# A change to a kernel

A Trainium2 kernel in raw Bass. Each change is traced through the code before it is run; then its result is given, and at the end why.

## The inputs

From the reference program:

~~~python
D_MODEL = 1024
BATCH = 1
SEQ = 512
DEPTH = 1
MIX_WIDTH = D_MODEL
CONV_WIDTH = MIX_WIDTH // 2
CONV_GROUPS = 8
CONV_K = 3
HGRN_WIDTH = MIX_WIDTH - CONV_WIDTH
HGRN_HEAD_DIM = 128
HGRN_HEADS = HGRN_WIDTH // HGRN_HEAD_DIM
CHUNK = 64
IN_COLS = 3 * CONV_WIDTH + 4 * HGRN_WIDTH
N_MEM = 256
MEM_HEADS = 4
MEM_HEAD_DIM = D_MODEL // MEM_HEADS
PEER_HEADS = 8
PEER_N_KEYS = 128
PEER_N_EXPERTS = PEER_N_KEYS * PEER_N_KEYS
PEER_DK = 128
PEER_TOPK = 16
PEER_BLOCK = 128
EPS = 1e-6
kernel_name = "hymba_conv_hgrn2_memxattn_peer"
_drawn_inputs = setup_inputs
def setup_inputs(seed: int = 0) -> dict:
    key = jax.random.key(seed)
    ks = jax.random.split(key, 24)
    f32 = jnp.float32
    L, D = DEPTH, D_MODEL
    def nrm(k, shape, scale):
        return jax.random.normal(k, shape, f32) * scale
    def gain(k, shape):
        return 1.0 + 0.02 * jax.random.normal(k, shape, f32)
    return {
        "x": jax.random.normal(ks[0], (BATCH, SEQ, D), f32),
        "mem": jax.random.normal(ks[1], (BATCH, N_MEM, D), f32),
        "mix_norm_w": gain(ks[2], (L, D)),
        "w_in": nrm(ks[3], (L, D, IN_COLS), D ** -0.5),
        "conv_w": nrm(ks[4], (L, CONV_K, CONV_WIDTH), CONV_K ** -0.5),
        "conv_norm_w": gain(ks[5], (L, CONV_WIDTH)),
        "hgrn_lb_logits": 0.1 * jax.random.normal(ks[6], (L + 1, HGRN_WIDTH), f32),
        "hgrn_norm_w": gain(ks[7], (L, HGRN_WIDTH)),
        "w_out": nrm(ks[8], (L, MIX_WIDTH, D), MIX_WIDTH ** -0.5),
        "xattn_norm_w": gain(ks[9], (L, D)),
        "mem_norm_w": gain(ks[10], (L, D)),
        "wq_mem": nrm(ks[11], (L, D, D), D ** -0.5),
        "wkv_mem": nrm(ks[12], (L, D, 2 * D), D ** -0.5),
        "wo_mem": nrm(ks[13], (L, D, D), D ** -0.5),
        "ffn_norm_w": gain(ks[14], (L, D)),
        "peer_w_query": nrm(ks[15], (L, D, PEER_HEADS * 2 * PEER_DK), D ** -0.5),
        "peer_sub_keys": nrm(ks[16], (L, PEER_HEADS, 2, PEER_N_KEYS, PEER_DK), PEER_DK ** -0.5),
        "peer_down": nrm(ks[17], (L, PEER_N_EXPERTS, D), D ** -0.5),
        "peer_up": nrm(ks[18], (L, PEER_N_EXPERTS, D), 0.5),
        "final_norm_w": gain(ks[19], (D,)),
    }
def setup_inputs(seed=0):
    import zlib
    import numpy as np
    out = dict(_drawn_inputs(seed))
    spreads = {}
    factors = {'hgrn_lb_logits': 4.178,
     'hgrn_norm_w': 3.102,
     'xattn_norm_w': 6.272,
     'mem_norm_w': 5.1,
     'final_norm_w': 8.062,
     'ffn_norm_w': 7.712}
    for name, (base, spread) in spreads.items():
        noise = np.random.default_rng([zlib.crc32(name.encode()), seed]).standard_normal(out[name].shape)
        drawn = base * np.exp(spread * noise) if base else spread * noise
        out[name] = __import__('jax').numpy.asarray(drawn.astype(out[name].dtype))
    for name, factor in factors.items():
        out[name] = (out[name] * factor).astype(out[name].dtype)
    return out
~~~

## The kernel

This version passes the check below. Parts that the changes do not touch are left out, as marked.

~~~python
from contextlib import ExitStack
import concourse.bass as bass
from concourse import mybir
F32 = mybir.dt.float32
F32R = mybir.dt.float32r
BF16 = mybir.dt.bfloat16
U32 = mybir.dt.uint32
ALU = mybir.AluOpType
ACT = mybir.ActivationFunctionType
AX_X = mybir.AxisListType.X
P = 128
D = 1024
KC = D // P
SEQ = 512
NT = SEQ // P
# ... lines 16 to 21 left out
NCH = SEQ // CH
MH = 4
DH = D // MH
PH = 8
NK = 128
TK = 16
NEG = -3.0e38
EPS = 1e-6
RING = 4
# ... lines 31 to 35 left out
DT = NT - 1
DN = DT * P
TILES_LAST = (ST, 0, 1, 2)
CHOSEN = (DT - 1,) + tuple(range(DT - 1))
EXP_AT = (16, 32, 52)
TURN_AT = (20, 40, 60)
AHEAD = TURN_AT[-1]
TB = 8
STEPS = DN // TB
HOTS = 3
PER_GROUP = 6
GROUPS = STEPS // PER_GROUP
DURING = AHEAD + PER_GROUP * GROUPS
DCH = DN // CH
# ... lines 50 to 52 left out
PIECES_AT = (1, 1, 1, 1, 1, 1, 2, 0)
SLOTS = PH * TK
RING_A, RING_B, RING_C = 7, 4, 8
RING_U = 8
EDGE = 32
PARTS = P // EDGE
EDGE_SLOTS = SLOTS // PARTS
# ... lines 60 to 71 stand in the diff
UPPER = 0xFFFF0000
FIRST_GATHER = 0
KEEP = 16
SPILL = NK - KEEP
def row_stream():
    stream, own, edge = [], 0, 0
    for k in range(ROWS):
        if edge < EDGE_SLOTS and k >= FIRST_EDGE:
            stream.append((True, edge))
            edge += 1
        else:
            stream.append((False, own))
# ... lines 84 to 90 stand in the diff
    ctx = ExitStack()
    with ctx:
        def sem(name):
            return ctx.enter_context(nc.semaphore(name))
        KB = 256
        with ExitStack() as over:
            def aliased(name, kb, shape, now):
                if kb > now:
                    over.enter_context(nc.sbuf_tensor(f"pad{kb}", [P, (kb - now) * KB], F32))
# ... lines 100 to 102 left out
            hT_half = [aliased("hT_high", 60, [KC, SEQ], 60), aliased("hT_low", 76, [KC, SEQ], 76)]
            wgt_half = [aliased("wgt_high", 121, [4, DN], 92), aliased("wgt_low", 127, [4, DN], 127)]
# ... lines 105 to 109 left out
        with ExitStack() as over:
            pT_half, qT_half, KT_half, Vm_half = [None] * 2, [None] * 2, [None] * 2, [None] * 2
            pT_half[1] = aliased("attn_p_low", 92, [2, MT, SEQ], 0)
            qT_half[0] = aliased("attn_q_high", 108, [KC, SEQ], 100)
            pT_half[0] = aliased("attn_p_high", 132, [2, MT, SEQ], 124)
            qT_half[1] = aliased("attn_q_low", 140, [KC, SEQ], 140)
# ... lines 116 to 119 left out
        kept = ctx.enter_context(nc.sbuf_tensor("kept", [P, 44 * KB], F32))
        under_w = ctx.enter_context(nc.sbuf_tensor("under_w", [P, 16 * KB], F32))
        arena = ctx.enter_context(nc.sbuf_tensor("arena", [P, int(147.5 * KB)], F32))
        psum = ctx.enter_context(nc.psum_tensor("psum", [P, 8, 512], F32))
        def at(kb, n, *dims):
            where, kb = (kept, kb) if kb < 44 else (under_w, kb - 44) if kb < 60 else (arena, kb - 60)
            a = where[:, int(kb * KB):int(kb * KB) + n]
            if len(dims) == 2:
                return a.rearrange("p (a b) -> p a b", a=dims[0])
            if len(dims) == 3:
                return a.rearrange("p (a b c) -> p a b c", a=dims[0], b=dims[1])
            return a
        x = at(0, NT * D, NT, D)
        vec = at(16, NV)
        ident = at(16.5, P)
# ... lines 135 to 147 left out
        ring = at(28, RING * D, RING, D)
        hn = at(92, NT * D, NT, D)
        proj = at(108, 24 * SEQ, 24, SEQ)
# ... lines 151 to 155 left out
        kk = at(92, HH * SEQ, HH, SEQ)
        G = at(100, HH * SEQ, HH, SEQ)
        expN = at(164, HH * SEQ, HH, SEQ)
        aT = at(172, HH * SEQ, HH, SEQ)
        keN = at(180, HH * SEQ, HH, SEQ)
        S = at(92, HH * NCH * P, HH, NCH, P)
        sq, rinv = expN, pF
        reset = at(204, SEQ)
        prob = at(124, 2 * NT * NM, 2, NT, NM)
        qpT = at(108, 16 * DN, 16, DN)
# ... lines 166 to 169 left out
        class TopK:
            def __init__(self, lists, small, rows):
# ... lines 172 to 178 left out
                self.quot = at(small + 4, 2 * PH * TK, 2, PH, TK)
                self.taken = at(small + 5, PH * TK // 2).bitcast(BF16).rearrange("p (h k) -> p h k", h=PH)
                self.posf = at(small + 2, PH * TK).bitcast(BF16).rearrange("p (q m r) -> p q m r", q=2, r=2)
                self.ebest = at(small + 5.5, PH * TK, PH, TK)
                self.hk = at(small + 6, rows * P, rows, P)
        dense_k, sparse_k = TopK(108, 124, 5), TopK(184, 92, 2)
        hk = dense_k.hk
        esum = at(27.75, 16)
        hkT = at(132.5, 5 * DN // 2).bitcast(BF16).rearrange("p (a n r) -> p a n r", a=5, r=2)
        hid = [at(138, DE), at(204, DE)]
# ... lines 189 to 201 stand in the diff
        pieces = gate_ps.bitcast(BF16).rearrange("p (n q r) -> p n q r", q=3, r=2)
        gate_f, gate_r = psum[:, 1, 256:256 + P], psum[:, 1, 384:384 + P]
        topf = psum[:, 1, 0:16 * TK]
        PAIRS = TB // 2
        hot_j = at(92, HOTS * TB * P // 2).bitcast(BF16).rearrange("p (s n j r) -> p s n j r", s=HOTS, n=PAIRS, r=2)
        hot_g = at(98, HOTS * 3 * TB * P // 2).bitcast(BF16)\
            .rearrange("p (s n q i r) -> p s n q i r", s=HOTS, q=3, n=PAIRS, r=2)
        hot_i = at(205.5, TB * P // 2).bitcast(BF16).rearrange("p (n i r) -> p n i r", n=PAIRS, r=2)
        stage = at(140, 2 * P * CH, 2, P, CH)
        hid_ones = [at(156, 10 * DN, 10, DN), at(133, 3 * DN, 3, DN)] + [at(kb, DN, 1, DN) for kb in (114, 205.5, 138)]
        hid_kept = [at(kb, DN) for kb in [156 + 1.5 * j for j in range(10)] + [133, 134.5, 136, 114, 205.5, 138]]
        uraw = at(76, RING_U * D, RING_U, D)
        wraw = at(108, 4 * DN, 4, DN)
        gates = [at(kb, FAR * GT * CH, FAR, GT * CH) for kb in (116, 45, 50, 55)]
        hidr = at(60, 4 * DN, 4, DN)
# ... lines 217 to 226 left out
        dot_done, gel3_ready, sparse_added = sem("dot_done"), sem("gel3_ready"), sem("sparse_added")
# ... lines 228 to 237 left out
        ffnn = Norm("ffn", x, hn, hT_half, DT, V_FFN, 12, (4, 5, 6, 7))
# ... lines 239 to 261 left out
        best_ready, e_ready, hk_ready, hk_tr, hkT_out = (
            sem(n) for n in ("best_ready", "e_ready", "hk_ready", "hk_tr", "hkT_out"))
        hot_ready, gate_done, gate_out = (sem(n) for n in ("hot_ready", "gate_done", "gate_out"))
# ... lines 265 to 273 left out
        edge_moved, edge_ones = sem("edge_moved"), sem("edge_ones")
        dve_step, act_step, pool_step = sem("dve_step"), sem("act_step"), sem("pool_step")
# ... lines 276 to 295 left out
        def _(sp):
            def load_block(b, s):
                sp.dma_start(ring[:, s, :], front_w[bass.ds(b, 1)].rearrange("b p n -> (b p) n")).then_inc(wt[s], 16)
            def load_down(i, s):
                sp.dma_start(ring[:, s, :], down_in[bass.ds(i, 1)].rearrange("b p n -> (b p) n")).then_inc(wt[s], 16)
# ... lines 301 to 326 left out
            for g in range(4):
# ... lines 328 to 331 left out
                if g == 0:
                    sp.wait_ge(gate_done, 2 * STEPS)
# ... lines 334 to 336 left out
                if g == 3:
                    for s in range(2):
                        sp.wait_ge(stored[s], 16 * PIECES * ((FAR + 1 - s) // 2))
                    sp.wait_ge(dot_done, ROWS)
# ... lines 341 to 362 left out
            with sp.Fori(0, NK // 16 - 2) as r:
# ... lines 364 to 380 left out
        def _(pool):
# ... lines 382 to 384 left out
            step(nc.gpsimd.memset(ident, 0.0))
            nc.gpsimd.affine_select(out=ident, in_=ident, compare_op=ALU.not_equal, fill=1.0, base=0,
# ... lines 387 to 396 left out
            def low(b, s):
                pool.wait_ge(high_ready, b + 1)
                nc.gpsimd.tensor_tensor(w_low[:, s, :], ring[:, s, :], w_hi[:, s, :].bitcast(F32),
                                        ALU.subtract).then_inc(low_ready, 1)
            nc.gpsimd.memset(aT, 0.0).then_inc(consts, 1)
            def kv_low_part(n):
                pool.wait_ge(kv_high, n + 1)
                high, raw, lo = kv_part(n)
                nc.gpsimd.tensor_tensor(lo, raw, high.bitcast(F32), ALU.subtract).then_inc(kv_low, 1)
            with pool.Fori(0, 10) as r:
                for s in range(4):
                    low(r * 4 + s, s)
            for b in range(40, 56):
# ... lines 410 to 412 left out
                elif b >= 54:
                    kv_low_part(b - 54 + 6)
            with pool.Fori(14, FRONT // 4) as r:
                for s in range(4):
                    low(r * 4 + s, s)
            def down_row(k):
                if k < DOTS_A:
                    slot, landed, ring, ahead = k % RING_A, ld_a, rows_a, RING_A
                else:
                    slot, landed, ring, ahead = (k - DOTS_A) % RING_B, ld_b, rows_b, RING_B
                if k - ahead >= (0 if k < DOTS_A else DOTS_A):
                    pool.wait_ge(dot_done, k - ahead + 1)
                edge, j = STREAM[k]
                if edge and j == 0:
                    pool.wait_ge(edge_moved, 2 * 16 * PARTS)
                nc.gpsimd.indirect_dma_start(ring[slot], None, down_rows, bass.IndirectOffsetOnAxis(
                    (edge_idx if edge else idx3)[:, j:j + 1].bitcast(U32), 0))\
                    .then_inc(landed[slot], 16)
            k = 0
            for i in range(AHEAD + 2):
# ... lines 433 to 438 left out
                if i == FIRST_GATHER + 1:
                    while k < RING_A:
                        if k == 5:
                            pool.wait_ge(pk_done, KS + 4 * DT)
                        down_row(k)
                        k += 1
# ... lines 445 to 452 stand in the diff
            for i in range(AHEAD + 2, NK):
                low(FRONT + i, i % 4)
                for _ in range(DOTS_STEP[i - AHEAD] if i < DURING else DOTS_END[i - DURING] if i - DURING < len(DOTS_END) else ROWS):
                    if k < ROWS:
                        down_row(k)
                        k += 1
            assert k == ROWS
            up_rows = up_in.rearrange("b p n -> (b p) n")
            for k in range(SLOTS):
                if k < RING:
                    pool.wait_ge(block_used, USED + NK - RING + k + 1)
                elif k == RING:
# ... lines 465 to 471 left out
                nc.gpsimd.indirect_dma_start(rows_c[k % RING_C], None, up_rows,
                                             bass.IndirectOffsetOnAxis(idx3[:, k:k + 1].bitcast(U32), 0))\
                    .then_inc(ld_c[k % RING_C], 16)
        @block.scalar
        def _(act):
# ... lines 477 to 479 left out
            act.sem_inc(gate_out, 3)
# ... lines 481 to 500 left out
            def high(b, s, landed):
                act.wait_ge(wt[s], landed)
                nc.scalar.activation(w_hi[:, s, :], ring[:, s, :], ACT.Copy).then_inc(high_ready, 1)
# ... lines 504 to 593 left out
            nc.scalar.activation(junk[:, SEQ:2 * SEQ], junk[:, 0:SEQ], ACT.Exp, scale=-0.5).then_inc(conv_root, 1)
# ... lines 595 to 657 left out
            act.dma_start(ffn_row, ffn_in.to_broadcast([P, D])).then_inc(ld_last, 16)
# ... lines 659 to 669 left out
            for t in range(1, DT):
                act.wait_ge(x_added_to, MIXED + NT + t + 2)
                square(ffnn, t)
            root(ffnn, 0, DT)
            act.wait_ge(ffns.ready, KC)
            nc.scalar.activation(hT_half[0][:, :, DN:SEQ], hT_s, ACT.Copy).then_inc(ffns.high, 1)
# ... lines 676 to 682 left out
            def query_out(n):
# ... lines 684 to 687 left out
                ins = nc.scalar.activation(qpT[:, j, :], psum[:, bank, 0:DN], ACT.Copy)
                if n < 16 - RAW:
                    ins = nc.scalar.activation(qpT_s[:, j, :], psum[:, bank, DN:SEQ], ACT.Copy)
# ... lines 691 to 703 left out
            for c in range(4 * DT):
# ... lines 705 to 708 left out
                g = KEY_ORDER[c // DT]
                nc.scalar.activation(score[:, c % DT, g * 512:(g + 1) * 512], psum[:, PB[c], :], ACT.Copy)\
# ... lines 711 to 714 left out
            def early(i, s, landed, used, slot_free, done, first=False):
# ... lines 716 to 721 left out
                nc.scalar.activation(hid[s % 2], psum[:, 4 + s % 2, 0:DE], ACT.Gelu).then_inc(gelu_out, 1)
# ... lines 723 to 725 left out
            def early_at(i):
                early(i, i % 4, 16 * ((USED + i + 2) // 4 + 1), USED + i + 1, 16 * (i // 2) if i > 1 else None, i + 3, i == 0)
            def early_tiles(i0, i1):
                with act.Fori(i0 // 4, i1 // 4) as r:
# ... lines 730 to 732 left out
            for i in range(4):
                early_at(i)
            for q in range(PARTS):
                early_at(4 + q)
                act.dma_start(edge_h[q * EDGE:(q + 1) * EDGE], hn[E0:P, DT - 1, :].rearrange("p (k n) -> p k n", k=KC))\
                    .then_inc(edge_moved, 16)
            def turned_out(t):
                here = slice(t * P // 2, (t + 1) * P // 2)
                nc.scalar.activation(hkT[:, 0:4, here, :], psum[:, 0, :].rearrange("p (a n r) -> p a n r", a=4, r=2), ACT.Copy)\
                    .then_inc(hkT_out, 1)
                nc.scalar.activation(hkT[:, 4, here, :], psum[:, 2, 0:P].rearrange("p (n r) -> p n r", r=2), ACT.Copy)\
                    .then_inc(hkT_out, 1)
            for n in range(DT):
                early_tiles((4 + PARTS, TURN_AT[0], TURN_AT[1])[n], EXP_AT[n])
                act.wait_ge(best_ready, n + 2)
                nc.scalar.activation(dense_k.ebest, dense_k.ebest, ACT.Exp).then_inc(e_ready, 1)
                if n == 0:
                    early_at(EXP_AT[0])
                    for q in range(PARTS):
                        if q < 3:
                            early_at(EXP_AT[0] + 1 + q)
                        if q == 0:
                            act.wait_ge(idx_ready, 2)
                        act.dma_start(edge_idx[q * EDGE:(q + 1) * EDGE, :],
                                      idx_last[E0:P, q * EDGE_SLOTS:(q + 1) * EDGE_SLOTS]).then_inc(edge_moved, 16)
                elif n == 1:
                    early_tiles(EXP_AT[n], TURN_AT[n])
                    act.wait_ge(hk_tr, 1)
# ... lines 761 to 778 stand in the diff
                              stage[:, c % 2, q * rows:(q + 1) * rows, :].rearrange("p i n -> p (i n)"))\
# ... lines 780 to 786 stand in the diff
                    act.wait_ge(gate_done, m + 1)
                    nc.scalar.activation(
                        stage[:, c % 2, :, m % 16 * 4:(m % 16 + 1) * 4],
                        psum[:, m % 3, :].rearrange("p (n i) -> p i n", n=4), ACT.Copy).then_inc(gate_out, 1)
                if c:
                    if k == 0:
                        act.wait_ge(gate_out, 2 * n + 3)
# ... lines 794 to 797 left out
            for j in range(KEEP):
# ... lines 799 to 807 left out
                nc.scalar.activation(hid_kept[j][:, 0:DE], psum[:, 4 + i % 2, 0:DE], ACT.Gelu).then_inc(gelu_out, 1)
                if i == NK - 4:
                    act.wait_ge(dot_done, ROWS)
                    high_up(0, 0, 16)
                    weight_high(0, 0)
                if i == NK - 3:
                    act.wait_ge(dot_done, ROWS)
                    nc.scalar.activation(gel3, dot3, ACT.Gelu).then_inc(gel3_ready, 1)
# ... lines 816 to 825 left out
            with act.Fori(1, NK // RING_U) as r:
# ... lines 827 to 831 left out
            for n, t in enumerate(TILES_LAST):
                if t == ST:
                    act.wait_ge(sparse_added, SLOTS)
                elif n < NT - 1:
# ... lines 836 to 849 left out
        def _(dve):
            step = Steps(dve, dve_step)
            def norm_rows(u):
                whole = 2 if u.tiles == NT else u.tiles
                dve.wait_ge(u.root, 1)
                for t in range(whole):
                    nc.vector.tensor_scalar(u.dst[:, t, :], u.src[:, t, :], rs[:, u.col + t:u.col + t + 1], None, ALU.mult)\
                        .then_inc(u.h, 1)
                if whole < u.tiles:
                    dve.wait_ge(u.root, 2)
                    for c in (slice(0, D // 2), slice(D // 2, D)) if u is not mixn else (slice(0, D),):
                        for t in range(whole, u.tiles):
                            nc.vector.tensor_scalar(u.dst[:, t, c], u.src[:, t, c], rs[:, u.col + t:u.col + t + 1], None,
                                                    ALU.mult).then_inc(u.h, 1)
            def norm_gain(u):
                for k in range(KC):
                    dve.wait_ge(u.high, k + 1)
                    nc.vector.scalar_tensor_tensor(u.hT[1][:, k, 0:u.tiles * P], psum[:, u.banks[k % 4], 0:u.tiles * P],
                                                   vec[:, u.gain + k:u.gain + k + 1], u.hT[0][:, k, 0:u.tiles * P].bitcast(F32),
                                                   ALU.mult, ALU.subtract).then_inc(u.ready, 1)
# ... lines 870 to 874 left out
            step(nc.vector.tensor_tensor(lbm[:, 4:8], l0, lbm[:, 0:4], ALU.subtract))
            nc.vector.tensor_tensor(lbm[:, 8:12], l1, lbm[:, 0:4], ALU.subtract).then_inc(lb_step, 1)
            dve.wait_ge(lb_step, 2)
            step(nc.vector.tensor_tensor(lbm[:, 12:16], lbm[:, 4:8], lbm[:, 8:12], ALU.add))
            step(nc.vector.reciprocal(lbm[:, 16:20], lbm[:, 12:16]))
            step(nc.vector.tensor_tensor(lb, lbm[:, 4:8], lbm[:, 16:20], ALU.mult))
            step(nc.vector.tensor_scalar(oml, lb, -1.0, 1.0, ALU.mult, ALU.add))
            norm_rows(memn)
            for h in range(HH):
                dve.wait_ge(bank_free, 4 + h + 1)
                step(nc.vector.tensor_scalar(pF[:, h, :], pF[:, h, :], oml[:, h:h + 1], lb[:, h:h + 1],
                                             ALU.mult, ALU.add))
                nc.vector.tensor_scalar(kk[:, h, :], pF[:, h, :], -1.0, 1.0, ALU.mult, ALU.add).then_inc(fg_ready, 1)
# ... lines 888 to 897 left out
            nc.vector.tensor_tensor(Gc, gend.rearrange("p (c t) -> p c t", t=1).to_broadcast([P, HH * NCH, CH]), Gc,
                                    ALU.subtract).then_inc(G_ready, 1)
# ... lines 900 to 903 left out
            nc.vector.tensor_tensor(G, kk, G, ALU.mult).then_inc(qk_ready, 1)
            dve.wait_ge(bank_free, 16)
            def conv(c):
# ... lines 907 to 913 left out
                nc.vector.tensor_tensor(y, y, pB[:, c, :], ALU.mult).then_inc(conv_y, 1)
# ... lines 915 to 931 left out
            for h in range(HH):
                dve.wait_ge(a_done, h + 1)
                nc.vector.copy_predicated(
                    aT[:, h, :].rearrange("p (t c) -> p t c", c=P),
                    causal.bitcast(U32).rearrange("p (a c) -> p a c", a=1).to_broadcast([P, NT, P]),
# ... lines 937 to 941 left out
            for h in range(HH):
                dve.wait_ge(o_root, h + 1)
                step(nc.vector.scalar_tensor_tensor(rinv[:, h, :], rinv[:, h, :], vec[:, V_HGRN + h:V_HGRN + h + 1],
                                                    pG[:, h, :], ALU.mult, ALU.mult))
                step.put(nc.vector.tensor_tensor(rinv[:, h, :], rinv[:, h, :], psum[:, 4 + h, :], ALU.mult))
# ... lines 947 to 952 left out
            for c in range(CC + 1):
                if c < CC:
                    nc.vector.scalar_tensor_tensor(pB[:, c, :], pV[:, c, :], vec[:, V_CONV + c:V_CONV + c + 1],
                                                   junk[:, SEQ:2 * SEQ], ALU.mult, ALU.mult).then_inc(conv_y, 1)
                if c:
                    dve.wait_ge(conv_y, CC + c)
                    dve.wait_ge(y_high, c)
                    nc.vector.tensor_tensor(hT_half[1][:, c - 1, :], pB[:, c - 1, :], hT_half[0][:, c - 1, :].bitcast(F32),
                                            ALU.subtract).then_inc(y_ready, 1)
            def residual(done, hf, t, n):
                dve.wait_ge(product_done, done + (2 + n if hf else 1))
                nc.vector.tensor_tensor(x[:, t, hf * 512:(hf + 1) * 512], x[:, t, hf * 512:(hf + 1) * 512],
                                        psum[:, 4 * hf + t, :], ALU.add).then_inc(x_added_to, 1)
# ... lines 966 to 970 left out
            def score_max(h):
# ... lines 972 to 976 left out
                nc.vector.tensor_scalar(nmx[:, o:o + NT], mx[:, o:o + NT], -DH ** -0.5, None, ALU.mult).then_inc(sc_max, 1)
            def probabilities(h):
# ... lines 979 to 981 left out
                for t in range(NT):
                    nc.vector.tensor_scalar(prob[:, h % 2, t, :], prob[:, h % 2, t, :], rden[:, o + t:o + t + 1], None,
                                            ALU.mult).then_inc(p_ready, 1)
            def attended(h):
                for c in range(2):
                    dve.wait_ge(ao_high, 2 * h + c + 1)
                    nc.vector.tensor_tensor(hT_half[1][:, 2 * h + c, :], psum[:, 6 + c, :],
                                            hT_half[0][:, 2 * h + c, :].bitcast(F32), ALU.subtract).then_inc(ao_out, 1)
            def attention_q_low(b):
                dve.wait_ge(qp_high, b + 1)
                nc.vector.tensor_tensor(qT_half[1][:, b, :], psum[:, QB[b % 4], :], qT_half[0][:, b, :].bitcast(F32),
                                        ALU.subtract).then_inc(q_out, 1)
            def attention_p_low(h):
                for m in range(MT):
                    dve.wait_ge(qp_high, KC + MT * h + m + 1)
                    nc.vector.tensor_tensor(pT_half[1][:, h % 2, m, :], psum[:, 4 + m, :], pT_half[0][:, h % 2, m, :].bitcast(F32),
                                            ALU.subtract).then_inc(pT_out, 1)
# ... lines 999 to 1014 left out
            for n, t in enumerate(TILES_LAST):
                residual(MIX_PRODUCTS, 1, t, n)
                if n == 1:
                    dve.wait_ge(ffns.root, 1)
                    nc.vector.tensor_scalar(hn[:, ST, :], x[:, ST, :], rs[:, ffns.col:ffns.col + 1], None, ALU.mult)\
# ... lines 1020 to 1022 left out
            nc.vector.tensor_tensor(hT_half[1][:, :, DN:SEQ], hT_s, hT_half[0][:, :, DN:SEQ].bitcast(F32), ALU.subtract)\
                .then_inc(ffns.high, 1)
            norm_gain(ffnn)
            def dots(first, count):
                for k in range(first, first + count):
                    if k < DOTS_A:
                        slot, landed, ring, n = k % RING_A, ld_a, rows_a, k // RING_A
                    else:
# ... lines 1031 to 1044 stand in the diff
                    step.put(nc.vector.max(vals[:, 0:8], values))
                k = dots(k, between[0])
                step.end()
                for values, vals, index in lists:
                    step.put(nc.vector.max_index(index[:, 0:8], vals[:, 0:8], values))
                    step.put(nc.vector.match_replace(values, vals[:, 0:8], values, NEG))
                k = dots(k, between[1])
# ... lines 1052 to 1061 left out
            def choose(scores, u, k, between_scores, between_cand, between_hot, hk, hk_free, copied=(None,)):
                for part, groups in enumerate(copied):
# ... lines 1064 to 1066 left out
                    k = top16([(scores[:, j * NK:(j + 1) * NK], u.top[:, j, :], u.topi[:, j, :].bitcast(U32))
                               for j in range(part * each, (part + 1) * each)], k, between_scores)
                pairs = u.pairs.bitcast(BF16).rearrange("p (a r) -> p a r", r=2)
                step(nc.vector.tensor_copy(
                    pairs, u.topi.bitcast(U32).rearrange("p l (k r) -> p (l k) r", r=1).to_broadcast([P, 16 * TK, 2])))
                step.put(nc.vector.tensor_copy(topf, u.pairs))
                half = u.top.rearrange("p (h q) k -> p h q k", q=2)
                for a0, a1, b1, at0 in ((0, ROWS1, TK, 0), (ROWS1, TK, COLS2, ROWS1 * TK)):
                    both = [P, PH, a1 - a0, b1]
                    step.put(nc.vector.tensor_tensor(
                        u.cand[:, :, at0:at0 + (a1 - a0) * b1].rearrange("p h (a b) -> p h a b", b=b1),
                        half[:, :, 0, a0:a1].rearrange("p h (a b) -> p h a b", b=1).to_broadcast(both),
                        half[:, :, 1, 0:b1].rearrange("p h (a b) -> p h a b", a=1).to_broadcast(both), ALU.add))
                step.end()
                k = top16([(u.cand[:, h, :], u.best[:, h, :], u.pos[:, h, :].bitcast(U32)) for h in range(PH)], k, between_cand)
                nc.vector.tensor_tensor(u.ebest, u.best, u.best[:, :, 0:1].to_broadcast([P, PH, TK]), ALU.subtract)\
                    .then_inc(best_ready, 1)
                for j, bits in enumerate((4, 2)):
                    step.put(nc.vector.tensor_scalar(u.quot[:, j].bitcast(U32), u.pos.bitcast(U32), bits, None,
# ... lines 1086 to 1088 left out
                step(nc.vector.scalar_tensor_tensor(first, u.quot[:, 1].bitcast(U32),
                                                    float(ROWS1 - ROWS1 * TK // COLS2), u.quot[:, 0].bitcast(U32), ALU.add, ALU.max))
                step(nc.vector.tensor_scalar(u.taken, first, float(COLS2), float(ROWS1 * TK - ROWS1 * COLS2), ALU.mult, ALU.add))
                step(nc.vector.scalar_tensor_tensor(u.taken, first, float(TK), u.taken, ALU.mult, ALU.min))
                step(nc.vector.tensor_tensor(second, u.pos.bitcast(U32), u.taken, ALU.subtract))
                if hk_free:
                    dve.wait_ge(hk_tr, hk_free)
                chosen = topf.bitcast(BF16).rearrange("p (h q x) -> p h q x", h=PH, q=2)
                for q in range(2):
# ... lines 1098 to 1103 left out
                    step.put(nc.vector.tensor_tensor(
                        marks, marks,
                        chosen[:, :, q, :].rearrange("p h (m x) -> p h m x", m=1).to_broadcast([P, PH, TK // 2, 2 * TK]), ALU.mult))
                    k = dots(k, 1 if between_hot > 3 * q + 1 else 0)
                    step.end()
                    step.put(nc.vector.tensor_reduce(hk[:, q, :].rearrange("p (m r) -> p m r", r=2),
                                                     u.onehot.rearrange("p m a r -> p m r a"), AX_X, ALU.add))
# ... lines 1111 to 1113 left out
            def gates_of(u, dst, exps):
                dve.wait_ge(e_ready, exps)
                step(nc.vector.tensor_reduce(esum[:, 0:PH], u.ebest, AX_X, ALU.add))
                step(nc.vector.reciprocal(esum[:, 8:16], esum[:, 0:8]))
                return nc.vector.tensor_tensor(dst.rearrange("p (h k) -> p h k", k=TK), u.ebest,
                                               esum[:, 8:16].rearrange("p (h k) -> p h k", k=1).to_broadcast([P, PH, TK]),
                                               ALU.mult)
            dve.wait_ge(qs_out, RAW // 4)
            step(nc.vector.tensor_copy(hot_i[:, 0], iota.rearrange("p (j r) -> p j r", r=1).to_broadcast([P, P, 2])))
            step(nc.vector.tensor_copy(psum[:, 3, 0:P], at(205.5, P)))
            choose(score[:, ST, :], sparse_k, 0, (0, 0, 0, 0), (0, 0, 0, 0), 0, sparse_k.hk, 0, (2, KS))
            nc.vector.scalar_tensor_tensor(idx3.bitcast(U32), sparse_k.hk[:, 0, :], float(NK), sparse_k.hk[:, 1, :],
                                           ALU.mult, ALU.add).then_inc(idx_ready, 1)
            step(gates_of(sparse_k, gate3, 1))
# ... lines 1128 to 1155 stand in the diff
                    return hkT[:, q, n * PAIRS:(n + 1) * PAIRS, :].rearrange("p n (j r) -> p n j r", j=1).to_broadcast([P, PAIRS, P, 2])
                if n:
                    dve.wait_ge(hot_ready, 2 * n)
                if n % (P // TB) == 0:
                    t = n // (P // TB)
                    step.put(nc.vector.tensor_copy(
                        gate_ps.rearrange("p (m q) -> p q m", q=3),
                        at(132.5 + 2 * DN / 2 / KB, 3 * DN // 2).rearrange("p (q m) -> p q m", q=3)[:, :, t * P // 2:(t + 1) * P // 2]))
# ... lines 1164 to 1166 left out
                step.end()
                m = n % (P // TB) * PAIRS
                each = [P, PAIRS, 3, P, 2]
                nc.vector.tensor_tensor(
                    hot_g[:, s], hot_i.rearrange("p (n q) i r -> p n q i r", q=1).to_broadcast(each),
                    pieces[:, m:m + PAIRS].rearrange("p n q (i r) -> p n q i r", i=1).to_broadcast(each), ALU.mult)\
                    .then_inc(hot_ready, 1)
# ... lines 1174 to 1181 stand in the diff
                kd = dots(kd, DOTS_STEP[n])
            kd = dots(kd, ROWS - kd)
            dve.wait_ge(gate_done, 2 * STEPS)
            dve.wait_ge(stored[0], 16 * PIECES * ((FAR + 1) // 2))
            for ones_of in hid_ones:
                nc.vector.memset(ones_of[:, :, DE:DN], 1.0).then_inc(edge_ones, 1)
            def low_up(i, s):
                dve.wait_ge(up_high, i + 1)
                nc.vector.tensor_tensor(up_lo[:, up_slot(s), :], uraw[:, up_slot(s), :], up_hi[:, s % 4, :].bitcast(F32),
                                        ALU.subtract).then_inc(up_low, 1)
            def sparse_up(k, s, landed, added):
# ... lines 1193 to 1195 left out
                nc.vector.scalar_tensor_tensor(x[:, ST, :], rows_c[s], w3[:, bass.ds(k, 1)], x[:, ST, :],
                                               ALU.mult, ALU.add).then_inc(sparse_added, 1)
            def weigh(i, s, quad, gate_landed, landed, block, kept_hid=None):
# ... lines 1199 to 1204 left out
                nc.vector.tensor_tensor(
                    wraw[:, s % 4, 0:FAR * CH].rearrange("p (c n) -> p c n", n=CH),
                    h[:, 0:FAR * CH].rearrange("p (c n) -> p c n", n=CH),
                    gates[quad][:, :, (s % 4) * CH:(s % 4 + 1) * CH], ALU.mult).then_inc(w_raw, 1)
                nc.vector.tensor_tensor(
                    wraw[:, s % 4, FAR * CH:].rearrange("p (i n) -> p i n", i=1),
                    h[:, FAR * CH:].rearrange("p (i n) -> p i n", i=1),
                    stage[:, FAR % 2, bass.ds(block, 1), :], ALU.mult).then_inc(w_raw, 1)
            def weight_low(i, s):
                dve.wait_ge(w_high, i + 1)
                nc.vector.tensor_tensor(wgt_half[1][:, s, :], wraw[:, s, :], wgt_half[0][:, s, :].bitcast(F32),
                                        ALU.subtract).then_inc(w_ready, 1)
            dve.wait_ge(gate_out, 2 * STEPS + 3)
            dve.wait_ge(edge_ones, len(hid_ones))
            weigh(0, 0, 0, 16, SPILL + 3, SPILL, hid_kept[0])
            for s in range(15):
# ... lines 1221 to 1223 left out
                if s == 0:
                    dve.wait_ge(gel3_ready, 1)
                    step(nc.vector.tensor_tensor(w3, gel3, gate3, ALU.mult))
# ... lines 1227 to 1229 left out
            step(nc.vector.memset(hidr[:, :, DE:DN], 1.0))
            with dve.Fori(1, NK // 16) as r:
# ... lines 1232 to 1240 left out
            def accumulate(o):
                dve.wait_ge(out_done, o + 1)
                xs = x[:, o // 2, (o % 2) * 512:(o % 2 + 1) * 512]
                nc.vector.tensor_tensor(xs, xs, psum[:, o, :], ALU.add).then_inc(x_added, 1)
            def final(n, t, halves=(slice(0, D),)):
                dve.wait_ge(fin_root, n + 1)
                for c in halves:
                    nc.vector.scalar_tensor_tensor(fin_out[:, t, c], x[:, t, c], rs[:, t:t + 1], fin_w[:, c],
                                                   ALU.mult, ALU.mult).then_inc(fin_y, 1)
# ... lines 1250 to 1264 left out
        def _(pe):
            pe.wait_ge(consts, 6)
            def turn_chunk(u, k):
                for t in range(u.tiles):
                    ins = nc.tensor.transpose(psum[:, u.banks[k % 4], t * P:(t + 1) * P], u.dst[:, t, k * P:(k + 1) * P], ident)
                ins.then_inc(u.tr, 1)
            def keep_warm(n):
                for _ in range(n):
                    nc.tensor.matmul(psum[:, 3, :], ident, reset, start=True, stop=True)
            def turn_tiles(u):
                for t in range(u.tiles):
# ... lines 1276 to 1278 left out
                    for k in range(4):
                        ins = nc.tensor.transpose(psum[:, u.banks[k], t * P:(t + 1) * P], u.dst[:, t, k * P:(k + 1) * P], ident)
# ... lines 1281 to 1497 left out
            for k in range(KC):
                ins = nc.tensor.transpose(psum[:, k // 4, k % 4 * P:(k % 4 + 1) * P], hn[:, ST, k * P:(k + 1) * P], ident)
                if k % 4 == 3:
                    ins.then_inc(ffns.tr, 1)
            for q in range(RAW):
# ... lines 1503 to 1505 left out
                for k in range(KC):
                    if q == 0:
                        pe.wait_ge(ffns.ready, k + 1)
                    ins = nc.tensor.matmul(psum[:, 2 + q // 4 % 2, q % 4 * P:(q % 4 + 1) * P], ring[:, q % 4, k * P:(k + 1) * P],
# ... lines 1510 to 1528 left out
            for n in range(16):
                if n >= 4:
                    pe.wait_ge(qp_out, n - 3)
                columns(68 + n, n % 4, hT_half, SEQ if n < 16 - RAW else DN, 4 + n % 4)
# ... lines 1533 to 1538 left out
            for c in range(4 * DT):
                g, t = KEY_ORDER[c // DT], c % DT
                pe.wait_ge(qp_out, max(c // DT * 4 + 4, {4: 13, 5: 14}.get(PB[c], 0)))
# ... lines 1542 to 1547 left out
            def first_product(i, s):
                pe.wait_ge(gelu_out, i + 1)
                columns(i + FRONT, s, hT_half, DE, 4 + s % 2)
            def gate_step(n, h):
                pe.wait_ge(hot_ready, n * 2 + 2)
                for m in range(2):
                    pe.wait_ge(gate_out, n * 2 + (m + 1))
                    for t in range(4 * m, 4 * m + 4):
                        for q in range(3):
                            ins = nc.tensor.matmul(psum[:, (2 * h + m) % 3, t % 4 * P:(t % 4 + 1) * P],
                                                   hot_j[:, h % HOTS, t // 2, :, t % 2], hot_g[:, h % HOTS, t // 2, q, :, t % 2],
                                                   start=(q == 0), stop=(q == 2))
                    ins.then_inc(gate_done, 1)
# ... lines 1561 to 1563 left out
                        [up_hi[:, s % 4, d], up_lo[:, up_slot(s), d]])
            def second_product(i, s, first=False):
                pe.wait_ge(up_low, i + 1)
                pe.wait_ge(w_ready, i + 1)
                for o in range(2 * DT):
                    if first and o in (4, 5):
                        pe.wait_ge(gelu_out, NK + o - 3)
                    ins = three(psum[:, o, :], *up_operands(o, s), first, False)
                ins.then_inc(up_done, 1)
            pe.wait_ge(pk_out, KS + 8)
            def turn_indices(n, where):
                pe.wait_ge(hk_ready, n)
                if n > 1:
                    pe.wait_ge(hkT_out, 2 * (n - 1))
                for j in range(5):
                    out_j = psum[:, 0, j * P:(j + 1) * P] if j < 4 else psum[:, 2, 0:P]
                    ins = nc.tensor.transpose(out_j, where[:, j, :], ident)
                ins.then_inc(hk_tr, 1)
            with pe.Fori(0, TURN_AT[1] // 4) as r:
                for s in range(4):
                    first_product(r * 4 + s, s)
            turn_indices(1, hk)
            with pe.Fori(TURN_AT[1] // 4, AHEAD // 4 - 1) as r:
                for s in range(4):
                    first_product(r * 4 + s, s)
            for s in range(3):
# ... lines 1590 to 1602 stand in the diff
            pe.wait_ge(gate_out, 2 * STEPS + 3)
            second_product(0, 0, first=True)
            for s in range(1, RING_U):
                second_product(s, s)
            with pe.Fori(1, NK // RING_U - 1) as r:
                for s in range(RING_U):
                    second_product(r * RING_U + s, s)
# ... lines 1610 to 1613 left out
            for o in range(2 * DT):
# ... lines 1615 to 1617 left out
def kernel(**inputs):
# ... lines 1619 to 1650 left out
    args.append(nc.dram_tensor("out", (SEQ, D), F32, kind="ExternalOutput").ap())
# ... lines 1652 to 1655 left out
    return r.results[0]["out"].reshape(1, SEQ, D)
~~~

## The check

Each version is built for the chip and then run in the instruction-level simulator with its race detector on. The run must end, and the outputs must be finite and agree with the reference within bounds. A version can fail by a data race, a semaphore race, a deadlock, NaN or inf, wrong values, a read of memory that it has not written, or a refusal by the build. The simulator fills memory that was never written with NaN and refuses most reads of bytes that still belong to an earlier tile.

## Change 1, to the kernel above

~~~diff
--- before.py
+++ after.py
@@ -60,12 +60,13 @@
 DE = DN - EDGE
 E0, E_BASE = P - EDGE, P - 32
 ROWS = SLOTS + EDGE_SLOTS
-FIRST_EDGE = 32
+FIRST_EDGE = 44
+GEL_AT, SPLIT_AT, LAST_TURN = 12, 20, 28
 DOTS_SCORES = (3, 3, 3, 3)
 DOTS_CAND = (1, 1, 1, 1)
 DOTS_HOT = 6
 DOTS_A = DT * (sum(DOTS_SCORES) + sum(DOTS_CAND) + DOTS_HOT)
-DOTS_STEP = (0, 0) + (2,) * 6 + (1, 1, 2) * 12 + (1,) * 4
+DOTS_STEP = (0, 0) + (2,) * 10 + (1, 2, 2) * 12
 DOTS_END = (1,) * 14
 ROWS1, COLS2 = 3, 4
 CANDS = ROWS1 * TK + (TK - ROWS1) * COLS2
@@ -84,7 +85,7 @@
             own += 1
     return stream
 STREAM = row_stream()
-EDGE_DONE = max(k for k in range(ROWS) if STREAM[k][0]) + 1
+EDGE_DONE = FIRST_EDGE + EDGE_SLOTS
 V_MIX, V_CONV, V_HGRN, V_LB0, V_LB1, V_ATT, V_MEM, V_FFN, V_CW = 0, 8, 12, 16, 20, 24, 32, 40, 48
 NV = V_CW + 3 * CC
 def build(nc, x_in, mem_in, vecs_in, final_in, ffn_in, front_w, keys_in, down_in, down_rows, up_in, out, gate_dram, hid_dram):
@@ -189,13 +190,14 @@
         hk_last = at(104, 5 * P, 5, P)
         edge_idx, edge_dot, edge_gel = (at(106.5 + 0.125 * j, EDGE_SLOTS) for j in range(3))
         idx_last, edge_back = at(107, SLOTS), at(107.5, SLOTS)
-        edge_h = at(60, KC * SEQ, KC, SEQ)[:, :, DN:SEQ]
+        edge_h, own_h = (at(kb, KC * SEQ, KC, SEQ)[:, :, DN:SEQ] for kb in (60, 76))
         idx3, gate3, dot3, gel3, w3 = (at(23.5 + 0.5 * j, SLOTS) for j in range(5))
         ffn_row = at(180, D)
         rows_a = [at(184 + 4 * j if j < 5 else 152 + 4 * j, D) for j in range(RING_A)]
         rows_b = [at(116 + 4 * j, D) for j in range(RING_B)]
         rows_c = [at(kb, D) for kb in (28, 32, 36, 40, 68, 72, 156, 160)]
         h_row = psum[:, 6:8, :].rearrange("p a b -> p (a b)")
+        h_chunks = psum[:, 6:8, :].rearrange("p a (k n) -> p (a k) n", k=KC // 2)
         fin_out = at(60, NT * D, NT, D)
         iota2 = psum[:, 3, 0:P].bitcast(BF16).rearrange("p (j r) -> p j r", r=2)
         gate_ps = psum[:, 3, P:P + 3 * P // 2]
@@ -445,8 +447,8 @@
                 while k < DOTS_A and i > FIRST_GATHER and (k - RING_A) * (AHEAD - 8 - FIRST_GATHER) < (i - FIRST_GATHER - 1) * (DOTS_A - RING_A):
                     down_row(k)
                     k += 1
-            pool.wait_ge(hk_ready, DT)
-            pool.wait_ge(hk_tr, DT)
+            pool.wait_ge(hk_ready, DT - 1)
+            pool.wait_ge(hk_tr, DT - 1)
             while k < DOTS_A + RING_B:
                 down_row(k)
                 k += 1
@@ -761,18 +763,9 @@
                     turned_out(CHOSEN[1])
             for i in range(EXP_AT[-1], AHEAD - 1):
                 early_at(i)
-                if i == AHEAD - 6:
-                    act.wait_ge(dot_done, EDGE_DONE)
-                    step(nc.scalar.activation(edge_gel, edge_dot, ACT.Gelu))
-                if AHEAD - 6 <= i < AHEAD - 2:
-                    q = i - AHEAD + 6
-                    act.dma_start(edge_back[E0:P, q * EDGE_SLOTS:(q + 1) * EDGE_SLOTS],
-                                  edge_gel[q * EDGE:(q + 1) * EDGE, :]).then_inc(edge_moved, 16)
             act.wait_ge(hk_tr, 2)
             turned_out(CHOSEN[2])
             early_at(AHEAD - 1)
-            act.wait_ge(hk_tr, 3)
-            turned_out(CHOSEN[0])
             def store_gates(c, q):
                 rows = P // PIECES
                 act.dma_start(gate_dram[:, c, q * rows * CH:(q + 1) * rows * CH],
@@ -780,7 +773,19 @@
                     .then_inc(stored[c % 2], 16)
             for n in range(STEPS):
                 c, k = n // (CH // TB), n % (CH // TB)
-                early_at(AHEAD + n)
+                if n != LAST_TURN + 1:
+                    early_at(AHEAD + n)
+                if n == GEL_AT:
+                    act.wait_ge(dot_done, EDGE_DONE)
+                    step(nc.scalar.activation(edge_gel, edge_dot, ACT.Gelu))
+                if GEL_AT <= n < GEL_AT + PARTS:
+                    q = n - GEL_AT
+                    act.dma_start(edge_back[E0:P, q * EDGE_SLOTS:(q + 1) * EDGE_SLOTS],
+                                  edge_gel[q * EDGE:(q + 1) * EDGE, :]).then_inc(edge_moved, 16)
+                if n == LAST_TURN:
+                    act.wait_ge(hk_tr, DT)
+                    turned_out(CHOSEN[0])
+                    early_at(AHEAD + n + 1)
                 if k == 0 and c >= 2:
                     act.wait_ge(stored[c % 2], 16 * PIECES * (c // 2))
                 for m in (2 * n, 2 * n + 1):
@@ -1031,14 +1036,15 @@
                         slot, landed, ring, n = (k - DOTS_A) % RING_B, ld_b, rows_b, (k - DOTS_A) // RING_B
                     dve.wait_ge(landed[slot], 16 * (n + 1))
                     edge, j = STREAM[k]
-                    if edge:
-                        row = ring[slot].rearrange("p (k n) -> p k n", k=KC)
-                        ins = nc.vector.tensor_tensor_reduce(row, row, edge_h, 1.0, 0.0, ALU.mult, ALU.add,
-                                                             edge_dot[:, j:j + 1])
-                    else:
-                        ins = nc.vector.tensor_tensor_reduce(ring[slot], ring[slot], h_row, 1.0, 0.0, ALU.mult, ALU.add,
-                                                             dot3[:, j:j + 1])
-                    ins.then_inc(dot_done, 1)
+                    if k == FIRST_EDGE:
+                        dve.wait_ge(dot_done, k)
+                        dve.wait_ge(edge_moved, 16 * PARTS)
+                        step(nc.vector.tensor_tensor(h_chunks, edge_h, ffn_row.rearrange("p (k n) -> p k n", k=KC), ALU.mult))
+                    elif k == EDGE_DONE:
+                        dve.wait_ge(dot_done, k)
+                        step(nc.vector.tensor_copy(h_chunks, own_h))
+                    nc.vector.tensor_tensor_reduce(ring[slot], ring[slot], h_row, 1.0, 0.0, ALU.mult, ALU.add,
+                                                   (edge_dot if edge else dot3)[:, j:j + 1]).then_inc(dot_done, 1)
                 return first + count
             def top16(lists, k, between):
                 for values, vals, index in lists:
@@ -1128,28 +1134,24 @@
             dve.wait_ge(ld_last, 32)
             dve.wait_ge(qp_out, 16)
             step(nc.vector.tensor_tensor(h_row, hn[:, ST, :], ffn_row, ALU.mult))
+            step(nc.vector.tensor_copy(own_h, h_chunks))
             dve.wait_ge(pk_out, KS + 4 * DT)
             kd = 0
-            def gate_pieces(gate, where):
+            def gate_pieces(gate, where, rest):
                 step(nc.vector.tensor_scalar(where[:, 2, :].bitcast(U32), gate.bitcast(U32), UPPER, None, ALU.bitwise_and))
-                step(nc.vector.tensor_tensor(gate_r, gate, where[:, 2, :], ALU.subtract))
-                step(nc.vector.tensor_scalar(where[:, 3, :].bitcast(U32), gate_r.bitcast(U32), UPPER, None, ALU.bitwise_and))
-                nc.vector.tensor_tensor(where[:, 4, :], gate_r, where[:, 3, :], ALU.subtract).then_inc(hk_ready, 1)
+                step(nc.vector.tensor_tensor(rest, gate, where[:, 2, :], ALU.subtract))
+                step(nc.vector.tensor_scalar(where[:, 3, :].bitcast(U32), rest.bitcast(U32), UPPER, None, ALU.bitwise_and))
+                nc.vector.tensor_tensor(where[:, 4, :], rest, where[:, 3, :], ALU.subtract).then_inc(hk_ready, 1)
             for n, t in enumerate(CHOSEN):
                 kd = choose(score[:, t, :], dense_k, kd, DOTS_SCORES, DOTS_CAND, DOTS_HOT, hk if n else hk_last, max(n - 1, 0))
                 if n:
                     step(gates_of(dense_k, gate_f, n + 2))
-                    gate_pieces(gate_f, hk)
+                    gate_pieces(gate_f, hk, gate_r)
                 else:
                     nc.vector.scalar_tensor_tensor(idx_last.bitcast(U32), hk_last[:, 0, :], float(NK), hk_last[:, 1, :],
                                                    ALU.mult, ALU.add).then_inc(idx_ready, 1)
                     step.put(nc.vector.memset(edge_back[E_BASE:P, :], 1.0))
                     step(gates_of(dense_k, hk_last[:, 4, :], n + 2))
-                    dve.wait_ge(edge_moved, 16 * PARTS)
-                    step(nc.vector.tensor_tensor(edge_h, edge_h, ffn_row.rearrange("p (k n) -> p k n", k=KC), ALU.mult))
-            dve.wait_ge(edge_moved, 3 * 16 * PARTS)
-            step(nc.vector.tensor_tensor(hk_last[E_BASE:P, 4, :], hk_last[E_BASE:P, 4, :], edge_back[E_BASE:P, :], ALU.mult))
-            gate_pieces(hk_last[:, 4, :], hk_last)
             assert kd == DOTS_A
             def hots(n, s):
                 def index(q):
@@ -1174,8 +1176,13 @@
             for n in range(STEPS):
                 if n == 0:
                     dve.wait_ge(hkT_out, 2 * (DT - 1))
-                if n == 1:
+                if n == DN // TB - P // TB:
                     dve.wait_ge(hkT_out, 2 * DT)
+                if n == SPLIT_AT:
+                    dve.wait_ge(edge_moved, 3 * 16 * PARTS)
+                    step(nc.vector.tensor_tensor(hk_last[E_BASE:P, 4, :], hk_last[E_BASE:P, 4, :], edge_back[E_BASE:P, :],
+                                                 ALU.mult))
+                    gate_pieces(hk_last[:, 4, :], hk_last, idx_last)
                 if n >= HOTS:
                     dve.wait_ge(gate_done, 2 * (n + 1 - HOTS))
                 hots(n, n % HOTS)
@@ -1590,13 +1597,20 @@
                 first_product(AHEAD - 4 + s, s)
             turn_indices(2, hk)
             first_product(AHEAD - 1, 3)
-            turn_indices(3, hk_last)
-            with pe.Fori(0, STEPS // 12) as r:
+            pe.wait_ge(hkT_out, 2 * (DT - 1))
+            with pe.Fori(0, LAST_TURN // 12) as r:
                 for h in range(12):
                     first_product(r * 12 + (AHEAD + h), h % 4)
-                    if h == 0:
-                        pe.wait_ge(hkT_out, 2 * DT)
                     gate_step(r * 12 + h, h)
+            for n in range(LAST_TURN // 12 * 12, STEPS):
+                if n != LAST_TURN + 1:
+                    first_product(AHEAD + n, n % 4)
+                if n == LAST_TURN:
+                    pe.wait_ge(gate_out, 2 * n + 3)
+                    turn_indices(DT, hk_last)
+                    first_product(AHEAD + n + 1, (n + 1) % 4)
+                    pe.wait_ge(hkT_out, 2 * DT)
+                gate_step(n, n % 12)
             with pe.Fori(DURING // 4, NK // 4) as r:
                 for s in range(4):
                     first_product(r * 4 + s, s)
~~~

### Trace

1. The hunks in order.
- Constants: `FIRST_EDGE` 32 to 44; `GEL_AT, SPLIT_AT, LAST_TURN` = 12, 20, 28; new `DOTS_STEP`.
- `EDGE_DONE` becomes `FIRST_EDGE + EDGE_SLOTS`.
- Buffers: `own_h` at 76 KB, columns `DN:SEQ`; `h_chunks`, a chunked view of PSUM banks 6 and 7.
- Pool: waits on `hk_ready` and `hk_tr` drop from `DT` to `DT - 1`.
- ACT before the steps: the edge Gelu, four `edge_back` DMAs and the third `turned_out` leave.
- ACT in the steps: these return at n = 12..15 and n = 28.
- DVE `dots`: edge rows now use `h_row`, refilled at k = 44 and k = 76.
- DVE set-up: saves `own_h`; `gate_pieces` gets `rest`; the last tile's split leaves the place before the steps.
- DVE steps: the wait for `hkT_out` 6 moves from n = 1 to n = 32; the split runs at n = 20.
- PE: `turn_indices(3, hk_last)` moves to n = 28.

2. Counts. `DOTS_A` = 3 * (12 + 4 + 6) = 66. `DOTS_STEP` has 2 + 10 + 36 = 48 entries, which is `STEPS`, summing to 20 + 60 = 80. So 146 rows are done after the steps and 14 remain; `DOTS_END` has 14 ones. `row_stream` gives own rows 0..43, edge rows at k = 44..75, then 84 own rows: 128 own, 32 edge. `EDGE_DONE` = 76 is right. The counts close.

3. The shared `h_row`. Each `choose` consumes 22 rows, so k = 44 is the first row of the third tile and k = 76 falls at step n = 7 (rows 66,67 at n = 2, and so on to 74,75 at n = 6). Does the refill overtake a reader? `dve.wait_ge(dot_done, k)` precedes both refills, and `step` follows them. `h_chunks` has strides 512 and 128, which merge into eight chunks of 128 at offset k*128, the same order as `h_row`. Each VectorE instruction here has at most one PSUM tensor input, as the Trainium skill's PSUM page requires, and the writes are fp32. This closes.

4. `own_h` shares bytes with `hT_half[1][:, :, DN:SEQ]`. Does the PE still need them? `dve.wait_ge(qp_out, 16)` stands before the save, and `first_product` reads only 0:`DE` = 352. `ffn_row` at 180..184 must live until k = 44; `rows_a` occupies 184..204 and 172..180, so neither touches it. No printed later writer meets those bytes before k = 44.

5. PE and ACT at n = 28. PE: `first_product(88)`, wait `gate_out` 59, transposes into banks 0 and 2, `first_product(89)`, wait `hkT_out` 6, `gate_step(28)`. ACT: `early_at(88)`, wait `hk_tr` 3, `turned_out`, `early_at(89)`, then wait `gate_done` 57. `gate_out` reaches 3 + 56 = 59 after step 27, so banks 0 and 2 have been evacuated. DVE's split at n = 20 gives `hk_ready` 3 before that. DVE at n = 32 needs `gate_done` 60 later, after its wait for `hkT_out` 6, and PE gets through 28 without it. The 192 of `edge_moved` comes from ACT at n = 12..15, after `dot_done` 76, reached at n = 6. No cycle is seen.

6. Tile data. `CHOSEN` = (2, 0, 1), so the last-turned tile is 2, used from n = 32. `hots` reads `hkT` columns n*4 onward, so the wait at n = 48 - 16 = 32 covers the reader of `hkT`. But the old wait stood at n = 1, where tile 0 is in use. Why n = 1? The question is whether it protected something else.

7. Addresses. `hot_j` is 3*8*128/2 = 1536 words = 6 KB, at 92..98. `hot_g` is `HOTS * 3 * TB * P // 2` = 3*3*8*128/2 = 4608 words = 18 KB, at 98..116, with `s` outermost, so 6 KB per slot: slot 0 at 98..104, slot 1 at 104..110, slot 2 at 110..116. This ends exactly where `rows_b` starts.
 `hk_last = at(104, 5 * P, 5, P)` is 640 words, at 104..106.5. `edge_idx` is at 106.5, `edge_dot` at 106.625, `edge_gel` at 106.75, `idx_last` at 107..107.5, `edge_back` at 107.5..108. All of them lie inside slot 1 of `hot_g`. The old wait at n = 1 came after the last use of all these bytes.

8. The step n = 1 after the change. `n >= HOTS` is false, `n == 32` is false, and no dots run (`DOTS_STEP[1]` is 0). `dve.wait_ge(hot_ready, 2 * n)` orders only DVE's own earlier step. The write `nc.vector.tensor_tensor(hot_g[:, s], ...)` with s = 1 then covers 104..110. Readers still to come:
 - Pool: gathers for k = 66..69 are issued after `pool.wait_ge(hk_tr, DT - 1)` and read `edge_idx`. DVE waits for those rows' `landed` only at n = 2 and n = 3. At n = 1 nothing orders the write behind these index reads. Gathers k = 70..75 come later still, after `dot_done` 67 and up, and read overwritten indices.
 - DVE: k = 66..75 put results in `edge_dot[:, j:j + 1]` for j = 22..31 during n = 2..6.
 - ACT: Gelu of `edge_dot` at n = 12; by then slot 1 was rewritten at n = 4, 7 and 10.
 - DVE: at n = 20 `hk_last[:, 4, :]` is read as gates; PE transposes `hk_last` at n = 28.

9. Does some semaphore order the other direction? At n = 2 DVE writes `edge_dot` column 22 through `tensor_tensor_reduce`, inside slot 1, which PE reads in `gate_step(1, 1)` through `hot_g[:, h % HOTS, ...]`. DVE's first wait on that read is `gate_done` 2 * (4 + 1 - 3) = 4 at n = 4. So k = 66 at n = 2 can write while PE reads: a second unordered pair. ACT's `edge_gel` write at n = 12 and the first two `edge_back` DMAs meet slot 1 traffic likewise, with no order against n = 13. Whatever order the engines take, these pairs have no semaphore between them.

10. Other outcomes. Were the timing benign, gates and indices of tile 2 would still be hot-vector bytes, so values would be wrong, and a gather index might go out of bounds. Those consequences come with or after the unordered accesses of n = 1 and n = 2. The body of `hots` is partly left out, yet its printed last instruction writes the slot and the printed step loop shows no protecting wait.

11. Weighing. Counts, `h_row` reuse, PSUM banks and the PE/ACT handshake hold. The moved wait and edge rows leave `hot_g` slot 1 overlapping live `hk_last`, `edge_idx` and `edge_dot`. The earliest and schedule-independent fault is the DVE write at n = 1 against the Pool gathers' reads of `edge_idx`, followed by the `edge_dot` write against PE. The race detector is expected to report this first; wrong values or a bad index rank behind it.

Verdict before the run: it fails with a data race (chance of passing: 3 in 100).

### Result

The version failed with a data race.

~~~text
RaceCondition: Single-core race (core 0)
WRITE(arena) without proper synchronization with prior op READ(arena) that updates ld_down_rows_b0 to 16, but this WRITE only waited on ld_down_rows_b0 >= 0.
Prior Instruction I-1203 :  PL DMACopy out=[dt.float32@arena_set+14336:[[37760, 128], [1, 1024]]] in=[dt.float32@down_rows_set:[[1024, 16384], [1, 1024]], dt.uint32@arena_set+11926:[[37760, 128], [1, 1]], R[Pool_last_index_1201]] queue=qPoolDynamic mode=Copy oob_is_err=True cce_op=AluOpType.bypass single_packet=False ant_dge_precooked=False  update:S[ld_down_rows_b0]+=16
Current Instruction I-5658 : DVE TensorTensor wait:S[dve_step]>=624 out=[dt.bfloat16@arena_set+22528:[[75520, 128], [1, 3072]]] in=[dt.bfloat16@arena_set+74496:[[75520, 128], [256, 4], [0, 3], [1, 256]], dt.bfloat16@psum_set+3352:[[8192, 128], [2, 12], [0, 128], [1, 2]]] op=AluOpType.mult  update:S[hot_ready]++1
~~~

## Trying a fix

Step 8 found it: I-5658 writes `hot_g` slot 1 (word 11264, 104 KB) while I-1203, the k = 66 gather, reads `edge_idx` column 22 (word 11926). All six tail buffers need bytes free through n = 28; `hT_low` columns `DN:SEQ` serve once `own_h` leaves.

~~~diff
--- before.py
+++ after.py
@@ -188,8 +188,8 @@
         hkT = at(132.5, 5 * DN // 2).bitcast(BF16).rearrange("p (a n r) -> p a n r", a=5, r=2)
         hid = [at(138, DE), at(204, DE)]
-        hk_last = at(104, 5 * P, 5, P)
-        edge_idx, edge_dot, edge_gel = (at(106.5 + 0.125 * j, EDGE_SLOTS) for j in range(3))
-        idx_last, edge_back = at(107, SLOTS), at(107.5, SLOTS)
-        edge_h, own_h = (at(kb, KC * SEQ, KC, SEQ)[:, :, DN:SEQ] for kb in (60, 76))
+        hk_last = at(76, 5 * SEQ, 5, SEQ)[:, :, DN:SEQ]
+        edge_idx, edge_dot, edge_gel = (at(91.5 + 0.125 * j, EDGE_SLOTS) for j in range(3))
+        idx_last, edge_back = at(87.5, SLOTS), at(89.5, SLOTS)
+        edge_h, own_h = at(60, KC * SEQ, KC, SEQ)[:, :, DN:SEQ], at(180, D, KC, P)
         idx3, gate3, dot3, gel3, w3 = (at(23.5 + 0.5 * j, SLOTS) for j in range(5))
         ffn_row = at(180, D)
@@ -1040,5 +1040,7 @@
                         dve.wait_ge(dot_done, k)
                         dve.wait_ge(edge_moved, 16 * PARTS)
-                        step(nc.vector.tensor_tensor(h_chunks, edge_h, ffn_row.rearrange("p (k n) -> p k n", k=KC), ALU.mult))
+                        step(nc.vector.tensor_tensor(edge_h, edge_h, ffn_row.rearrange("p (k n) -> p k n", k=KC), ALU.mult))
+                        step(nc.vector.tensor_copy(own_h, h_chunks))
+                        step(nc.vector.tensor_copy(h_chunks, edge_h))
                     elif k == EDGE_DONE:
                         dve.wait_ge(dot_done, k)
@@ -1135,5 +1137,4 @@
             dve.wait_ge(qp_out, 16)
             step(nc.vector.tensor_tensor(h_row, hn[:, ST, :], ffn_row, ALU.mult))
-            step(nc.vector.tensor_copy(own_h, h_chunks))
             dve.wait_ge(pk_out, KS + 4 * DT)
             kd = 0
~~~

The buffers fill the eight 128-word column blocks of `hT_low`, which `first_product` does not read and `hot_g` does not meet. At k = 44 `own_h` takes over the bytes of `ffn_row` after its last read; the restore at n = 7 precedes the `stage` writes of n = 8 through `hot_ready` and `gate_done`. The risk is a left-out access to either place, or a later fault that the first one hid; a pass is likely. Chance of passing: 83 in 100.

The patched version passed the check.

The run confirms that the moved buffers and the new place of `own_h` hold together in the simulator; it was not run on a chip, and no hunk was tested alone. This cures the fault by taking the buffers out of slot 1, with no `wait_ge` line added. It moves the save of `own_h` from the set-up to k = 44 and adds one more copy there, from `edge_h` to `h_chunks`. "All six tail buffers need bytes free through n = 28" is false: `edge_idx` is last read by the gather for k = 75, and of the six only `hk_last` is still read at n = 28.

## Why change 1 failed

The rule, from the message and the code: a write into reused bytes must be ordered, directly or through a chain of waits, after every earlier use of those bytes by another engine or its DMAs. Before the change, `dve.wait_ge(hkT_out, 2 * DT)` at n = 1 came after the edge rows, their Gelu and the last transposes. A chip would be harmed (not run): the gather for k = 70 waits for `dot_done` 67, reached after the n = 1 write, so it reads hot-vector bytes as an index.

The trace in hindsight. The forecast of a data race was right, and steps 7 and 8 decided it: the pair that step 8 put first is the very pair in the message. Step 8's overwrite for k = 70..75 and step 9's pair, `edge_dot` column 22 against PE's slot 1 read, follow from the code but were not reported. The patched version has neither, since those buffers left slot 1. Its pass also supports the counts of step 2 and the n = 28 handshake of step 5, which stand there unchanged. It keeps the `dot_done` waits of step 3 but not the `own_h` place of step 4. Step 10 noted the left-out part of `hots`; its printed last instruction sufficed.

To carry over. When a semaphore wait is moved later because its named data is needed later, list every buffer whose bytes overlap the reads and writes between the old and new place; the wait may also have been guarding those.
